# A change to a kernel

A Trainium2 kernel in raw Bass. Each change is traced through the code before it is run; then its result is given, and at the end why.

## The inputs

From the reference program:

~~~python
D_MODEL = 1024
BATCH = 1
SEQ = 256
DEPTH = 1
DEC_BATCH = 8
DEC_SEQ = 1
PAST_LEN = 2048
PAGE_SIZE = 128
N_META = 16
D_POOL = D_MODEL // 2
N_POOL_GROUPS = 4
POOL_GROUP = D_POOL // N_POOL_GROUPS
POOL_WINDOWS = (2, 4, 8, 16)
POOL_BUF = max(POOL_WINDOWS) - 1
D_CONV = D_MODEL // 2
CONV_WIDTH = 3
CONV_BUF = CONV_WIDTH - 1
D_IN_PROJ = D_POOL + 3 * D_CONV + 2 * D_MODEL
N_EXPERTS = 32
TOP_K = 4
D_FF = D_MODEL
SWIGLU_LIMIT = 7.0
SWIGLU_ALPHA = 1.702
MOE_BLOCK = 128
RMS_EPS = 1e-5
kernel_name = 'hybrid_pool_shortconv_moe_step'
_drawn_inputs = setup_inputs
def setup_inputs(seed: int = 0) -> dict:
    key = jax.random.key(seed)
    ks = jax.random.split(key, 24)
    n = jax.random.normal
    f32 = jnp.float32
    return {
        'x_prompt': n(ks[0], (BATCH, SEQ, D_MODEL), f32),
        'x_sample': n(ks[1], (DEC_BATCH, DEC_SEQ, D_MODEL), f32),
        'state_pool': n(ks[2], (DEPTH, DEC_BATCH, POOL_BUF, D_POOL), f32),
        'state_conv': n(ks[3], (DEPTH, DEC_BATCH, CONV_BUF, D_CONV), f32),
        'meta_tokens': n(ks[4], (N_META, D_MODEL), f32),
        'g_mix': 1.0 + 0.01 * n(ks[5], (DEPTH, D_MODEL), f32),
        'w_in': n(ks[6], (DEPTH, D_MODEL, D_IN_PROJ), f32) * D_MODEL ** -0.5,
        'w_pool_grp': n(ks[7], (DEPTH, N_POOL_GROUPS, POOL_GROUP, POOL_GROUP), f32) * POOL_GROUP ** -0.5,
        'pool_scale': 1.0 + 0.02 * n(ks[8], (DEPTH, D_POOL), f32),
        'w_pool_up': n(ks[9], (DEPTH, D_POOL, D_MODEL), f32) * D_POOL ** -0.5,
        'w_conv': n(ks[10], (DEPTH, CONV_WIDTH, D_CONV), f32) * CONV_WIDTH ** -0.5,
        'w_conv_out': n(ks[11], (DEPTH, D_CONV, D_MODEL), f32) * D_CONV ** -0.5,
        'w_o': n(ks[12], (DEPTH, D_MODEL, D_MODEL), f32) * D_MODEL ** -0.5,
        'g_ffn': 1.0 + 0.01 * n(ks[13], (DEPTH, D_MODEL), f32),
        'w_router': n(ks[14], (DEPTH, D_MODEL, N_EXPERTS), f32) * D_MODEL ** -0.5,
        'b_router': 0.01 * n(ks[15], (DEPTH, N_EXPERTS), f32),
        'w_gu': n(ks[16], (DEPTH, N_EXPERTS, D_MODEL, 2 * D_FF), f32) * D_MODEL ** -0.5,
        'b_gu': 0.01 * n(ks[17], (DEPTH, N_EXPERTS, 2 * D_FF), f32),
        'w_down': n(ks[18], (DEPTH, N_EXPERTS, D_FF, D_MODEL), f32) * D_FF ** -0.5,
        'b_down': 0.01 * n(ks[19], (DEPTH, N_EXPERTS, D_MODEL), f32),
        'g_final': 1.0 + 0.01 * n(ks[20], (D_MODEL,), f32),
    }
def setup_inputs(seed=0):
    import zlib
    import numpy as np
    out = dict(_drawn_inputs(seed))
    spreads = {}
    factors = {'b_gu': 8.0, 'b_down': 8.0, 'g_final': 5.868}
    for name, (base, spread) in spreads.items():
        noise = np.random.default_rng([zlib.crc32(name.encode()), seed]).standard_normal(out[name].shape)
        drawn = base * np.exp(spread * noise) if base else spread * noise
        out[name] = __import__('jax').numpy.asarray(drawn.astype(out[name].dtype))
    for name, factor in factors.items():
        out[name] = (out[name] * factor).astype(out[name].dtype)
    return out
~~~

## The kernel

This version passes the check below. Parts that the changes do not touch are left out, as marked.

~~~python
from contextlib import ExitStack
import concourse.bass as bass
from concourse import mybir
ALU = mybir.AluOpType
ACT = mybir.ActivationFunctionType
AXX = mybir.AxisListType.X
F32 = mybir.dt.float32
F32R = mybir.dt.float32r
BF16 = mybir.dt.bfloat16
I32 = mybir.dt.int32
U32 = mybir.dt.uint32
P = 128
D = 1024
KT = D // P
HALF = 512
CH = HALF // P
META, PROMPT, SAMPLE = 16, 256, 8
TOK = PROMPT + SAMPLE
COLS = META + TOK
# ... lines 20 to 23 left out
SLOTS = 64
# ... lines 25 to 32 left out
WIN_SLOTS = 6
# ... lines 34 to 48 left out
def build(nc, x_prompt, x_sample, state_pool, state_conv, meta_tokens, g_mix, w_in, w_pool_grp, pool_scale,
          w_pool_up, w_conv, w_conv_out, w_o, g_ffn, w_router, b_router, w_gu, b_gu, w_down, b_down, g_final,
          y_prompt, y_sample, new_pool_prompt, new_conv_prompt, new_pool_sample, new_conv_sample):
    with ExitStack() as ctx:
        def sb(name, shape, dt=F32):
            return ctx.enter_context(nc.sbuf_tensor(name, shape, dt))
        def sem(name):
            return ctx.enter_context(nc.semaphore(name))
        with nc.sbuf_tensor("win_low", [P, WIN_SLOTS, 2 * D], F32R) as win_low, \
                nc.sbuf_tensor("win_high", [P, 2, 2 * D], F32R) as win_high, \
                nc.sbuf_tensor("h_high", [P, KT, COLS], F32R) as h_high, \
                nc.sbuf_tensor("values", [P, 10880 - KT * COLS], F32), \
                nc.sbuf_tensor("cb_high", [P, CH, TOK], F32R) as cb_high, \
                nc.sbuf_tensor("pa_low", [P, CH, TOK], F32R) as pa_low, \
                nc.sbuf_tensor("cb_low", [P, CH, TOK], F32R) as cb_low, \
                nc.sbuf_tensor("between", [P, 14336 - 10880 - 3 * CH * TOK], F32), \
                nc.sbuf_tensor("pa_high", [P, CH, TOK], F32R) as pa_high, \
                nc.sbuf_tensor("end_of_ring", [P, 8 * 2 * D - 14336 - CH * TOK], F32), \
                nc.sbuf_tensor("h_low", [P, KT, COLS], F32R) as h_low, \
                nc.sbuf_tensor("rest_of_half", [P, CH * D - KT * COLS], F32), \
                nc.sbuf_tensor("pool_low", [P, CH, D], F32R) as pool_low:
            pass
        with nc.sbuf_tensor("first_slots", [P, 4, 2 * D], F32), \
                nc.sbuf_tensor("wo_high_1", [P, KT, HALF], F32R) as wo_high_1, \
                nc.sbuf_tensor("wo_low_1", [P, KT, HALF], F32R) as wo_low_1, \
                nc.sbuf_tensor("second_slots", [P, 7, 2 * D], F32), \
                nc.sbuf_tensor("m_low", [P, KT, PROMPT], F32R) as m_low, \
                nc.sbuf_tensor("wo_low_0", [P, KT, HALF], F32R) as wo_low_0, \
                nc.sbuf_tensor("wo_high_0", [P, KT, HALF], F32R) as wo_high_0:
            pass
        gu_ring = sb("gu_ring", [P, 2 * KT, 2 * D])
        down_ring = sb("down_ring", [P, KT, D])
        Y = sb("Y", [P, NT, D])
        with nc.sbuf_tensor("m_high", [P, 7, HALF], F32R) as m_high:
            pass
        XP = sb("XP", [P, 7, D], BF16)
        work = sb("work", [P, 2112])
        table = sb("table", [P, E, 2 * NT])
        bias_gu = sb("bias_gu", [P, E, 2, CH, 2])
        ident = sb("ident", [P, P])
        slot_no = sb("slot_no", [P, 2 * SLOTS])
        pick = sb("pick", [P, NT, SLOTS], BF16)
        first_scale = sb("first_scale", [P, 1])
        pick_twice = sb("pick_twice", [P, NT, 2 * SLOTS])
        XgT = sb("XgT", [P, KT, SLOTS])
        with nc.sbuf_tensor("below", [P, P], F32) as below:
            pass
        with nc.sbuf_tensor("junk", [P, 2 * NT * P], BF16) as junk, \
                nc.sbuf_tensor("before_spread", [P, NT * P], F32) as before_spread:
            pass
        spread = sb("spread", [P, NT, P], F32R)
        spread_last = sb("spread_last", [P, NT, P], F32R)
        slot_gate = sb("slot_gate", [P, 1])
        slot_gate_last = sb("slot_gate_last", [P, 1])
        actT = sb("actT", [P, CH, 2, SLOTS])
        with nc.sbuf_tensor("rest_high", [P, HALF], F32) as rest_high, \
                nc.sbuf_tensor("rest_low", [P, HALF], F32) as rest_low:
            pass
        tail_rows = rest_high
        y_high = sb("y_high", [P, HALF], F32R)
        y_low = sb("y_low", [P, HALF], F32R)
        params = sb("params", [P, 32])
        cur = sb("cur", [P, NT])
        cur_back = sb("cur_back", [P, 2 * NT])
        stat = sb("stat", [P, 4, NT])
        more_sb = sb("more_sb", [P, 1], I32)
        PS = ctx.enter_context(nc.psum_tensor("PS", [P, 8, HALF], F32))
        hgu = work[:, 0:1024]
        sig = work[:, 1024:1536]
        act_last = work[:, HALF:2 * HALF].rearrange("p (j h s) -> p j h s", j=CH, h=2)
        poolT = work[:, 0:480].rearrange("p (c b r) -> p c b r", c=CH, r=PBUF)
        convT = work[:, 480:544].rearrange("p (c b r) -> p c b r", c=CH, r=CBUF)
        tails = sb("tails", [P, CH, TAILS])
        u_cols, cv_cols = tails[:, :, 0:PBUF + SAMPLE], tails[:, :, PBUF + SAMPLE:TAILS]
        scr_a = work[:, 1568:1840]
        scr_b = work[:, 1840:2112]
# ... lines 125 to 130 stand in the diff
        cT = low[:, 3360:4480].rearrange("p (k t) -> p k t", t=COLS)
        bT = low[:, 4480:5536].rearrange("p (k t) -> p k t", t=TOK)
        cvT = low[:, 5536:6656].rearrange("p (k t) -> p k t", t=COLS)
        gatesT = low[:, 6656:10880].rearrange("p (k t) -> p k t", t=TOK)
        pmT = low[:, 10880:11936].rearrange("p (k t) -> p k t", t=TOK)
        paT = low[:, 11936:12992].rearrange("p (k t) -> p k t", t=TOK)
        cbT = low[:, 12992:14048].rearrange("p (k t) -> p k t", t=TOK)
        mT = low[:, 14336:16384].rearrange("p (k t) -> p k t", t=PROMPT)
        bgu_rows = low[:, 6656:6656 + HALF]
        pool_rows = low[0:SAMPLE * PBUF, 8704:9216]
        conv_rows = low[0:SAMPLE * CBUF, 9216:9728]
        param_rows = low[0:16, 9728:9856]
        g_mix_rows = [work[32 * h:32 * h + 1, 0:HALF] for h in range(2)]
        one_rows = [work[32 * h:32 * h + 1, D:D + P] for h in range(2)]
        g_mix_all = PS[:, 0:2, :].rearrange("p h n -> p (h n)")
        gffn_rows = low[0:2, 9856:9856 + HALF]
        grp = low[:, 14336:14848].rearrange("p (g d) -> p g d", g=CH)
        done_mark = sb("done_mark", [P, 1])
        eps = sb("eps", [P, 1])
        samp_second = sb("samp_second", [SAMPLE, HALF], BF16)
        XN1 = low[:, 10880:13952].rearrange("p (t n) -> p t n", t=NT)
        samp_stage = work[0:SAMPLE, 0:D]
        wr = sb("wr", [P, KT, E])
        br_all = sb("br_all", [P, E])
        bdown_rows = [Y[at:at + E, 2, :] for at in BD_AT]
        GT = [[work[BD_AT[(t + h) % NT]:BD_AT[(t + h) % NT] + E, 1536 + P * h:1536 + P * h + P] for h in range(2)]
              for t in range(NT)]
        rests = {(2, 0): rest_high[:], (2, 1): rest_low[:],
                 (0, 0): actT[:].rearrange("p j h s -> p (j h s)"), (0, 1): XgT[:].rearrange("p k s -> p (k s)"),
                 (1, 0): rest_high[:], (1, 1): rest_low[:]}
        early = [pick_twice[:].rearrange("p t s -> p (t s)"), before_spread[:]]
        taken = [0, 0]
        def route(where, n):
            at = taken[where]
            taken[where] += n
            assert taken[where] <= NT * P
            return early[where][:, at:at + n]
# ... lines 168 to 170 left out
        pick_first = route(1, SLOTS)
# ... lines 172 to 183 left out
        wo_half = [down_ring[:, 0:CH, :].rearrange("p a b -> p (a b)").rearrange("p (k n) -> p k n", k=KT),
# ... lines 185 to 190 left out
        pool_up = down_ring[:, CH:2 * CH, :]
# ... lines 192 to 216 left out
        first_part = sem("first_part")
        first_rest = sem("first_rest")
# ... lines 219 to 246 left out
        pooled = sem("pooled")
        summed = sem("summed")
        m_rounded = sem("m_rounded")
        m_split = sem("m_split")
        wo_rounded = sem("wo_rounded")
        wo_split = sem("wo_split")
        wo_high_read = [sem(f"wo_high_read{h}") for h in range(2)]
        wo_low_read = sem("wo_low_read")
        gated = sem("gated")
        mixed = sem("mixed")
        wo_done = sem("wo_done")
        samp_staged = sem("samp_staged")
        resid = sem("resid")
        x2_turned = sem("x2_turned")
        x2_kept = sem("x2_kept")
        wr_ready = sem("wr_ready")
        counted = sem("counted")
        pick_early = sem("pick_early")
        scale_ready = sem("scale_ready")
        logits_done = sem("logits_done")
        shifted = sem("shifted")
        exped = sem("exped")
        mask_ready = sem("mask_ready")
        ranks = sem("ranks")
        gt_turned = sem("gt_turned")
        gt_kept = sem("gt_kept")
        bias_done = sem("bias_done")
        bias_added = sem("bias_added")
        more_ready = sem("more_ready")
        stored = sem("stored")
        gu_landed = [sem(f"gu_landed{s}") for s in range(KT)]
        beside_landed = sem("beside_landed")
        next_landed = sem("next_landed")
        down_landed = [sem(f"down_landed{h}") for h in range(2)]
        gu_used = sem("gu_used")
        down_used = sem("down_used")
        pick_ready = sem("pick_ready")
# ... lines 284 to 289 stand in the diff
        spread_ready = sem("spread_ready")
        gate_kept = sem("gate_kept")
        up_kept = sem("up_kept")
        gate_turned = sem("gate_turned")
        up_turned = sem("up_turned")
        cur_ready = sem("cur_ready")
        back_ready = sem("back_ready")
        g_biased = sem("g_biased")
        g_ready = sem("g_ready")
        u_biased = sem("u_biased")
        u_ready = sem("u_ready")
        sig_ready = sem("sig_ready")
        gu_product = sem("gu_product")
        act_ready = sem("act_ready")
        high_ready = sem("high_ready")
        low_ready = sem("low_ready")
        scattered = sem("scattered")
        added = sem("added")
        last_landed = [sem(f"last_landed{q}") for q in range(CH)]
        gfin_landed = sem("gfin_landed")
        fin = sem("fin")
        block = ctx.enter_context(nc.Block())
        def h_pieces(h):
            return [h[:, 4 * q:4 * q + 4, META + P * t:META + P * t + P] for t in range(2) for q in range(2)] + \
                [h[:, :, COLS - SAMPLE:COLS], h[:, :, 0:META]]
        def turned_pieces():
            last = PS[:, 3, 0:KT * (SAMPLE + META)].rearrange("p (k t) -> p k t", k=KT)
            return [PS[:, 4 + q, :].rearrange("p (k t) -> p k t", k=CH) for q in range(4)] + \
                [last[:, :, 0:SAMPLE], last[:, :, SAMPLE:SAMPLE + META]]
        def first_column(n):
            return (0, NEAR, META, NEAR)[n // 4] if n < 16 else META
        def z_evacuated(pe, n):
            if n < 12:
                pe.wait_ge(z_kept, n + 1)
            elif n < 16:
                pe.wait_ge(cv_done, n - 11)
            else:
                pe.wait_ge(z_kept, n - 3)
        @block.sync
        def _(sp):
            for t in range(2):
                sp.dma_start(Y[:, t, :], x_prompt[0, P * t:P * t + P, :]).then_inc(x_landed[t], 16)
# ... lines 332 to 354 left out
            def load_first_rows(e, rows, js, signal):
                src = w_down[0, e, 0:HALF, :].rearrange("(p j) n -> p j n", j=CH)
                sp.dma_start(rows, src[:, js, :]).then_inc(signal, 16)
            load_first_rows(0, down_beside[:], slice(0, 2), beside_landed)
# ... lines 359 to 366 left out
                sp.dma_start(gu_ring[:, KT * parity + k, :],
                             w_gu[0, e, HALF * h:HALF * h + HALF, :].rearrange("(p r) n -> p r n", r=CH)[:, r, :]
                             ).then_inc(gu_landed[CH * parity + k // 2], 16)
            def load_gu(e, parity, m):
                h, q = divmod(m, 2)
                src = w_gu[0, bass.ds(e, 1), HALF * h:HALF * h + HALF, :].rearrange("a (p q r) n -> (a p) q (r n)", q=2, r=2)
                sp.dma_start(gu_ring[:, KT * parity + 2 * m:KT * parity + 2 * m + 2, :].rearrange("p s n -> p (s n)"),
                             src[:, q, :]).then_inc(gu_landed[CH * parity + m], 16)
            def load_half(e, parity, h):
                src = w_gu[0, bass.ds(e, 1), HALF * h:HALF * h + HALF, :].rearrange("a (p r) n -> (a p) (r n)", r=CH)
                at = KT * parity + CH * h
                sp.dma_start(gu_ring[:, at:at + CH, :].rearrange("p s n -> p (s n)"), src
                             ).then_inc(gu_landed[CH * parity + 2 * h], 16)
                sp.sem_inc(gu_landed[CH * parity + 2 * h + 1], 16)
            def load_down(e, h, dynamic):
                rows = slice(HALF * h, HALF * h + HALF)
                src = w_down[0, bass.ds(e, 1), rows, :].rearrange("a (p j) n -> (a p) (j n)", j=CH) \
                    if dynamic else w_down[0, e, rows, :].rearrange("(p j) n -> p (j n)", j=CH)
                sp.dma_start(down_ring[:, CH * h:CH * h + CH, :].rearrange("p j n -> p (j n)"), src
                             ).then_inc(down_landed[h], 16)
            load_wo(0)
            load_wo(1)
            load_row(1, 1, 0)
            sp.wait_ge(cb_ready, 4)
            for k in (1, 2):
                load_row(1, 1, k)
            sp.wait_ge(branches, 4)
            for k in (0, 2):
                load_row(0, 0, k)
            sp.wait_ge(branches, 8)
            for k in (1, 3):
                load_row(0, 0, k)
            sp.wait_ge(mixed, 8)
            for k in (3, 4, 5, 6):
                load_row(1, 1, k)
            sp.wait_ge(wo_high_read[0], 1)
            sp.wait_ge(wo_split, 2)
# ... lines 404 to 410 stand in the diff
                load_row(0, 0, 4 + j)
            load_row(1, 1, 7)
            sp.wait_ge(wo_low_read, 1)
# ... lines 414 to 419 stand in the diff
                    load_down(e, h, True)
            def item_gu(i, e, parity, chunks=range(CH)):
                for m in chunks:
                    sp.wait_ge(gu_used, 8 * i + (2 * m - 14))
                    load_gu(e, parity, m)
            def item_half(i, e, parity, halves=range(2)):
                for h in halves:
                    sp.wait_ge(gu_used, 8 * i + (4 * h - 12))
                    load_half(e, parity, h)
            for k in range(2):
                sp.wait_ge(gu_used, k + 1)
                load_row(2, 0, k)
            item_gu(2, 2, 0, (1, 2, 3))
            item_gu(3, 3, 1)
            sp.wait_ge(down_used, 2)
            load_first_rows(1, down_ring[:, 2:4, :], slice(2, 4), down_landed[0])
            sp.wait_ge(down_used, 4)
            load_down(1, 1, False)
            item_half(4, 4, 0)
            item_down(2, 2)
            with sp.Fori(0, AHEAD - 1) as pair:
                i = sp.snap(2 * pair + 3)
                e1 = sp.snap(2 * pair + 4)
                e2 = sp.snap(2 * pair + 5)
                e3 = sp.snap(2 * pair + 6)
                item_half(i + 2, e2, 1)
                item_down(i, i)
                item_half(i + 3, e3, 0)
                item_down(i + 1, e1)
            first, second = (0,), (1,)
            i = 2 * AHEAD + 1
            item_half(i + 2, i + 2, 1, first)
            item_down(i, i)
            with sp.Fori(0, HALVED) as pair:
                i = sp.snap(2 * pair + (2 * AHEAD + 2))
                e1 = sp.snap(2 * pair + (2 * AHEAD + 3))
                e2 = sp.snap(2 * pair + (2 * AHEAD + 4))
# ... lines 457 to 493 left out
                        item_down(before + 1, e0)
                        item_gu(before + 2, e1, 1)
            sp.wait_ge(gu_used, more * (8 * E) + 8 * (E - 1))
            for q in range(CH):
                h, j = q // 2, 2 * (q % 2)
                sp.dma_start(down_last[:, 2 * q:2 * q + 2, :],
                             w_down[0, E - 1, HALF * h:HALF * h + HALF, :].rearrange("(p j) n -> p j n", j=CH
                                                                                     )[:, j:j + 2, :]
                             ).then_inc(last_landed[q], 16)
            sp.dma_start(g_fin_all, g_final.rearrange("(a n) -> a n", a=1).to_broadcast([P, D])
                         ).then_inc(gfin_landed, 16)
            for t in range(2):
                sp.wait_ge(fin, t + 1)
                sp.dma_start(y_prompt[0, t * P:(t + 1) * P, :], Y[:, t, :]).then_inc(stored, 16)
            sp.wait_ge(fin, 3)
            sp.dma_start(y_sample[:, 0, :], Y[0:SAMPLE, 2, :]).then_inc(stored, 16)
            sp.wait_ge(stored, 16 * 9)
        @block.gpsimd
        def _(pool):
            nc.gpsimd.memset(ident[:], 0.0).then_inc(consts, 1)
            nc.gpsimd.memset(below[:], 1.0).then_inc(consts, 1)
            nc.gpsimd.memset(table[:], -1.0).then_inc(consts, 1)
            nc.gpsimd.iota(scr_a.bitcast(I32)[:, 0:2 * SLOTS], pattern=[[0, 2], [1, SLOTS]], base=0,
                           channel_multiplier=0).then_inc(consts, 1)
            pool.wait_ge(consts, 4)
            nc.gpsimd.memset(table[:, :, NT:2 * NT], 0.0).then_inc(consts, 1)
            nc.gpsimd.affine_select(out=ident[:], in_=ident[:], compare_op=ALU.not_equal, fill=1.0, base=0,
                                    pattern=[[-1, P]], channel_multiplier=1).then_inc(consts, 1)
            nc.gpsimd.affine_select(out=below[:], in_=below[:], compare_op=ALU.is_gt, fill=0.0, base=0,
                                    pattern=[[1, P]], channel_multiplier=-1).then_inc(consts, 1)
            nc.gpsimd.tensor_copy(slot_no[:], scr_a.bitcast(I32)[:, 0:2 * SLOTS]).then_inc(consts, 1)
            def first_chunk(block):
                return block.rearrange("p (k n) -> p k n", k=KT)[:, :, 0:P]
            pool.wait_ge(win_landed[0], 16)
            nc.gpsimd.tensor_copy(first_chunk(win_high[:, 0, :]), first_chunk(gu_ring[:, 0, :])).then_inc(win_first, 1)
            for k in range(KT):
                pool.wait_ge(m_rounded, k + 1)
# ... lines 531 to 536 stand in the diff
                act.dma_start(g_mix_rows[h], g_mix[:, HALF * h:HALF * h + HALF]).then_inc(gmix_landed, 16)
            act.dma_start(Y[0:SAMPLE, 2, :], x_sample[:, 0, :]).then_inc(x_landed[2], 16)
            act.dma_start(Y[SAMPLE:SAMPLE + META, 2, :], meta_tokens).then_inc(x_landed[2], 16)
            nc.scalar.preload_act_table(ACT.Sqrt)
            def sum_squares(t, rows, squares):
                nc.scalar.activation(squares, Y[rows, t, :], ACT.Square,
                                     accum_out=stat[rows, 0, t:t + 1]).then_inc(squared, 1)
            act.wait_ge(dve, 5)
            for t in range(NT):
                rows = slice(0, P if t < 2 else SAMPLE + META)
                act.wait_ge(x_landed[t], 16 if t < 2 else 32)
                sum_squares(t, rows, XN1[rows, t, :])
                act.wait_ge(squared, t + 1)
                nc.scalar.activation(stat[rows, 2, t:t + 1], stat[rows, 0, t:t + 1], ACT.Sqrt, scale=1.0 / D,
                                     bias=eps[rows, :]).then_inc(rooted, 1)
            def by_chunk(block, half):
                return block.rearrange("p (k n) -> p k n", k=KT)[:, :, P * half:P * half + P]
            def round_half(half):
                act.wait_ge(win_landed[0], 16)
                nc.scalar.activation(by_chunk(win_high[:, 0, :], half), by_chunk(gu_ring[:, 0, :], half),
                                     ACT.Copy).then_inc(win_rounded, 1)
            def round_block(b):
                act.wait_ge(win_landed[b % WIN_SLOTS], 16 * (b // WIN_SLOTS + 1))
                if b >= 2:
                    act.wait_ge(z_done, 2 * (b - 2) + 2)
                nc.scalar.activation(win_high[:, b % 2, :], gu_ring[:, b % WIN_SLOTS, :],
                                     ACT.Copy).then_inc(win_rounded, 1)
            def round_up(half):
                act.wait_ge(up_landed, 16)
                nc.scalar.activation(pool_high[:, 2 * half:2 * half + 2, :], pool_up[:, 2 * half:2 * half + 2, :],
                                     ACT.Copy).then_inc(up_rounded, 1)
            def round_convout(half):
                act.wait_ge(convout_landed[half], 16)
                nc.scalar.activation(conv_high[:, half, :], conv_out[:, half, :], ACT.Copy).then_inc(convout_rounded, 1)
            def keep_z(n):
                if n < 12:
                    dst = (uT, cT[:, :, NEAR:COLS], bT)[n // 4]
# ... lines 574 to 633 left out
            def root(n, t, squares):
                rows = slice(0, P if t < 2 else SAMPLE)
# ... lines 636 to 639 left out
            def half_squares(n, t, h):
                rows = slice(0, P if t < 2 else SAMPLE)
                if h:
                    act.wait_ge(meaned, 1 + ORDER.index(t))
                nc.scalar.activation(junk[rows, 0:HALF], Y[rows, t, HALF * h:HALF * h + HALF], ACT.Square,
                                     accum_out=stat[rows, 0, t:t + 1]).then_inc(squared, 1)
            def half_root(n, t):
                rows = slice(0, P if t < 2 else SAMPLE)
# ... lines 648 to 650 left out
            def part(n, t, h):
                rows = slice(0, P if t < 2 else SAMPLE)
                cols = slice(HALF * h, HALF * h + HALF)
                dst = XP[:, t, cols] if t < 2 else XP[0:SAMPLE, 6, cols]
                nc.scalar.activation(dst, Y[rows, t, cols], ACT.Copy, scale=stat[rows, 3, t:t + 1]
                                     ).then_inc(first_part, 1)
            def next_part(n, t, h):
                rows = slice(0, P if t < 2 else SAMPLE)
                cols = slice(HALF * h, HALF * h + HALF)
# ... lines 660 to 671 left out
            act.wait_ge(resid, 1)
# ... lines 673 to 676 left out
            act.wait_ge(resid, 2)
            half_squares(2, 0, 0)
            act.wait_ge(resid, 3)
# ... lines 680 to 683 left out
            act.wait_ge(resid, 4)
# ... lines 685 to 698 left out
            act.wait_ge(resid, 5)
# ... lines 700 to 768 left out
        def _(pe):
            mm = nc.tensor.matmul
            pe.wait_ge(gmix_landed, 32)
            pe.wait_ge(dve, 2)
            for h in range(2):
                last = mm(PS[:, h, :], one_rows[h], g_mix_rows[h], start=True, stop=True)
            last.then_inc(gmix_spread, 1)
            pe.wait_ge(consts, 8)
            def warm(n):
                for _ in range(n):
                    mm(PS[:, 2, 0:P], ident[:], ident[:], start=True, stop=True)
# ... lines 780 to 810 left out
            for n in range(NCHUNK):
# ... lines 812 to 820 left out
                def product(k, part, first, final):
                    w, h = parts[part]
                    return mm(PS[:, n % 4, 0:COLS - lo], w[:, k, P * (n % 2):P * (n % 2) + P], h[:, k, lo:COLS],
# ... lines 824 to 837 left out
                if n == 23:
# ... lines 839 to 841 left out
                    for g in range(CH):
                        mm(PS[:, 4 + g, 0:TOK], grp[:, g, :], pmT[:, g, :], start=True, stop=True
                           ).then_inc(grp_done, 1)
            def branch(n, m, of, weights, values):
                parts = tuple(zip(weights, values))
                for k in range(CH):
                    for part, (w, x) in enumerate(parts):
                        last = mm(PS[:, 4 + n % 4, 0:TOK], of(w, k, m), x[:, k, :],
# ... lines 850 to 869 left out
            def out_highs(t, h, ks=range(KT)):
                for k in ks:
                    pe.wait_ge(wo_rounded, 2 * h + k // 4 + 1)
                    pe.wait_ge(m_rounded, k + 1)
                    mm(PS[:, 2 * t + h, :], m_high_of(k)[:, t, :], wo_high[h][:, k, :], start=(k == 0), stop=False)
                    pe.wait_ge(m_split, k + 1)
                    last = mm(PS[:, 2 * t + h, :], m_low[:, k, P * t:P * t + P], wo_high[h][:, k, :],
                              start=False, stop=False)
                return last
            def out_lows(t, h, ks=range(KT)):
                for k in ks:
                    pe.wait_ge(wo_split, 2 * h + k // 4 + 1)
                    last = mm(PS[:, 2 * t + h, :], m_high_of(k)[:, t, :], wo_low[h][:, k, :], start=False,
# ... lines 883 to 886 left out
            def by_row(rows, t, k):
                m, q = divmod(k, CH)
                return Y[0:rows, t, HALF * m:HALF * m + HALF].rearrange("t (p r) -> t r p", r=CH)[:, q, :]
            def turn_samples():
                for k in range(KT):
                    last = nc.tensor.transpose(PS[:, 4, SAMPLE * k:SAMPLE * k + SAMPLE], by_row(SAMPLE, 2, k),
                                               ident[0:SAMPLE, 0:SAMPLE])
                last.then_inc(x2_turned, 1)
            def turn_rows(t, h):
                for k in range(CH):
                    last = nc.tensor.transpose(PS[:, TURN_BANKS[t][h], P * k:P * k + P], by_row(P, t, CH * h + k),
                                               ident[:])
                last.then_inc(x2_turned, 1)
            def route_rows(t, ks=range(KT)):
                rows = P if t < 2 else SAMPLE
                for k in ks:
                    last = mm(PS[0:rows, LOGIT_BANKS[t], E * t:E * t + 2 * E].rearrange("p (c e) -> p c e", c=2),
# ... lines 904 to 907 left out
            def count(at, lhsT, t, start, stop):
                return mm(PS[:, RANK_BANKS[at] if at < NT else COUNT_BANK, E * at:E * at + E], lhsT, mask_small[:, t, :], start=start, stop=stop)
# ... lines 910 to 914 left out
            def fill_early():
                mm(PS[:, 1, :].rearrange("p (c n) -> p c n", c=CH), ones[:], ones[:].unsqueeze(1).to_broadcast([P, CH, P]),
                   start=True, stop=True)
            def fill(n):
                for _ in range(n):
                    mm(PS[:, 1, :], ones[:], XP[:, 0, 0:HALF], start=True, stop=True)
# ... lines 921 to 925 left out
            for k in range(KT):
                for q in range(4):
                    last = mm(PS[32 * q:32 * q + SAMPLE, 4, 0:256], mT_samp[:, k, :],
# ... lines 929 to 933 left out
            pe.wait_ge(resid, 1)
# ... lines 935 to 942 left out
            pe.wait_ge(resid, 2)
            turn_rows(0, 0)
            out_highs(1, 1, range(2, 4)).then_inc(wo_high_read[1], 1)
            pe.wait_ge(resid, 3)
# ... lines 947 to 950 left out
            pe.wait_ge(resid, 4)
            turn_rows(0, 1)
            out_highs(1, 1, range(6, 8)).then_inc(wo_high_read[1], 1)
            out_lows(1, 1, range(0, 4)).then_inc(wo_low_read, 1)
            pe.wait_ge(x2_kept, 4)
            route_rows(0)
            out_lows(1, 1, range(4, 8))
            route_rows(1, range(0, 4))
            pe.wait_ge(mask_ready, 2)
            count(0, ones[:], 2, True, False)
            count(0, below_small[:], 0, False, True).then_inc(ranks, 1)
            pe.wait_ge(pick_early, 1)
            pe.wait_ge(resid, 5)
            turn_rows(1, 1)
            turn_tails()
            fill_early()
            pe.wait_ge(x2_kept, 5)
            route_rows(1, range(4, 8))
            def first_rows(k):
                return PS[:, FIRST_BANKS[k // CH], SLOTS * (k % CH):SLOTS * (k % CH) + SLOTS]
            def gather_parts(k, parts, first, final, rows=None):
                m, q = divmod(k, CH)
                for n, (part, t) in enumerate(parts):
                    last = mm(rows if rows is not None else PS[:, 5, SLOTS * k:SLOTS * k + SLOTS],
                              XP[:, part, HALF * m:HALF * m + HALF].rearrange("t (p r) -> t r p", r=CH)[:, q, :],
                              pick[:, t, :], start=(first and n == 0), stop=(final and n == len(parts) - 1))
                return last
            pe.wait_ge(third_part, 4)
            pe.wait_ge(pick_early, 2)
            for k in range(KT):
                gather_parts(k, ((0, 0), (2, 0), (4, 0), (6, 2)), k % CH == 0, False, first_rows(k))
            fill_early()
            pe.wait_ge(mask_ready, 3)
            count(1, ones[:], 2, True, False)
            count(1, ones[:], 0, False, False)
            count(1, below_small[:], 1, False, True).then_inc(ranks, 1)
            for n, t in enumerate(ORDER):
                last = count(3, ones[:], t, n == 0, n == NT - 1)
            last.then_inc(counted, 1)
# ... lines 990 to 996 stand in the diff
                pe.wait_ge(mask_ready, 4)
                for t in range(NT):
                    rows = P if t < 2 else SAMPLE
                    last = nc.tensor.transpose(PS[0:E, 4, P * t:P * t + rows], G[0:rows, t, :], ident[0:rows, 0:rows])
                last.then_inc(gt_turned, 1)
            def gather():
                for k in range(KT):
                    last = gather_parts(k, ((0, 0), (2, 0), (4, 0), (1, 1), (3, 1), (5, 1), (6, 2)), True, True)
                last.then_inc(gathered, 1)
            def scatter(t, way=spread, bank=6):
                halves = [(h, slice(SLOTS * h, SLOTS * h + SLOTS)) for h in range(2)]
                for h, rows in halves:
                    mm(PS[:, bank + h, :], way[rows, t, :], y_high[rows, :], start=True, stop=False)
                for h, rows in halves:
                    last = mm(PS[:, bank + h, :], way[rows, t, :], y_low[rows, :], start=False, stop=True)
                last.then_inc(scattered, 1)
            def bias_products(t):
                for h in range(2):
                    last = mm(PS[:, BIAS_BANKS[t] + h, :], GT[t][h],
                              bdown_rows[(t + h) % NT][:, HALF * h:HALF * h + HALF], start=True, stop=True)
                last.then_inc(bias_done, 1)
            def scatter_item(i, t):
                if t == 0:
                    pe.wait_ge(low_ready, i + 1)
                pe.wait_ge(added, 3 * i + (t + 1))
                scatter(t)
            def gate_up(i, u, landed, two_before):
                by_halves = type(i) is int and i == 0
                pe.wait_ge(*((first_half_ready, 1) if by_halves else (xg_ready, i + 1)))
                for k in range(KT):
                    if by_halves and k == CH:
                        pe.wait_ge(xg_ready, 1)
                    if k % 2 == 0:
                        by_row = 16 if k == 0 and u == 0 and two_before is not None else 0
                        pe.wait_ge(gu_landed[CH * u + k // 2], landed + by_row)
                    w = gu_ring[:, KT * u + k, :]
                    for b in range(2):
                        for h in range(2):
                            last = mm(PS[SLOTS * h:SLOTS * h + SLOTS, b, :], XgT[:, k, :],
# ... lines 1036 to 1040 left out
            def way_back(i, bank=4):
# ... lines 1042 to 1044 left out
                for t in range(NT):
                    last = mm(PS[:, bank, NT * P:NT * P + 1], pick_twice[:, t, :], cur_back[:, NT + t:NT + t + 1],
                              start=(t == 0), stop=(t == NT - 1))
                last.then_inc(spread_turned, 1)
            def down(i, weights=down_ring, landed=None, bank=4, before=None, acts=actT[:], beside=False):
# ... lines 1050 to 1053 left out
                for f in range(KT):
# ... lines 1055 to 1059 left out
                    for h in range(2):
                        last = mm(PS[SLOTS * h:SLOTS * h + SLOTS, bank, :], acts[:, f % 4, f // 4, :],
# ... lines 1062 to 1065 left out
                        if f == 1:
                            pe.wait_ge(low_ready, before + 1)
                        scatter(f // 2, spread, LAST_BANKS[f // 2])
            def turn(i):
                pe.wait_ge(gate_kept, i + 1)
                by_j = hgu.rearrange("s (b p j) -> s b j p", b=2, j=CH)
                for j in range(CH):
                    last = nc.tensor.transpose(PS[:, 2, P * j:P * j + P], by_j[:, 0, j, :], ident[:])
                last.then_inc(gate_turned, 1)
                pe.wait_ge(up_kept, i + 1)
                for j in range(CH):
                    last = nc.tensor.transpose(PS[:, 3, P * j:P * j + P], by_j[:, 1, j, :], ident[:])
                last.then_inc(up_turned, 1)
            def item(i, u, landed, before=None, two_before=None, biases=False):
                gate_up(i, u, landed, two_before)
                if before is not None:
                    way_back(before)
                if biases:
                    pe.wait_ge(gt_kept, 2 * NT + 2)
                    pe.wait_ge(late_landed, 80)
                    bias_products(0)
                    pe.wait_ge(gate_kept, i + 1)
                    pe.wait_ge(up_kept, i + 1)
                    bias_products(1)
                pe.wait_ge(pick_ready, i + 2)
                gather()
                if biases:
                    pe.wait_ge(bias_added, 1)
                    bias_products(2)
                if before is not None:
                    down(before, beside=(type(before) is int and before == 0))
                turn(i)
            gate_up(0, 0, 32, None)
            turn_gates()
            pe.wait_ge(pick_ready, 2)
            pe.wait_ge(third_part, 6)
# ... lines 1102 to 1108 stand in the diff
            with pe.Fori(0, more * (E // 2) + (E // 2 - 2)) as pair:
                item(2 * pair + 2, 0, 16 * pair + 48, 2 * pair + 1, 2 * pair)
                item(2 * pair + 3, 1, 16 * pair + 48, 2 * pair + 2, 2 * pair + 1)
            def from_end(n):
                return more * E + (E - n)
            last, before, two_before = from_end(1), from_end(2), from_end(3)
            landed = more * (8 * E) + (8 * E + 16)
            item(before, 0, landed, two_before, from_end(4))
            gate_up(last, 1, landed, two_before)
            way_back(before)
            turn(last)
            down(before)
            way_back(last, 5)
            pe.wait_ge(added, more * (3 * E) + (3 * (E - 3) + 4))
            down(last, down_last, last_landed, 5, before, act_last)
            pe.wait_ge(low_ready, last + 1)
            for t in range(NT):
                pe.wait_ge(added, more * (3 * E) + (3 * (E - 2) + t + 2))
                scatter(t, spread_last, LAST_BANKS[t])
        @block.vector
        def _(v):
            tt, ts, stt = nc.vector.tensor_tensor, nc.vector.tensor_scalar, nc.vector.scalar_tensor_tensor
            count = [0]
            def step(ins):
                count[0] += 1
                ins.then_inc(dve, 1)
                v.wait_ge(dve, count[0])
            def mark(ins):
                count[0] += 1
                ins.then_inc(dve, 1)
            def done():
                v.wait_ge(dve, count[0])
            for h in range(2):
                mark(nc.vector.memset(one_rows[h], 1.0))
            mark(nc.vector.memset(stat[:], 1.0))
            mark(nc.vector.memset(eps[:], EPS))
# ... lines 1145 to 1158 left out
            for t in range(NT):
                rows = slice(0, P if t < 2 else SAMPLE + META)
# ... lines 1161 to 1164 left out
                stt(XN1[rows, t, :], Y[rows, t, :], stat[rows, 3, t:t + 1], g_mix_all[rows, :], ALU.mult,
# ... lines 1166 to 1182 left out
            def up_rest(half):
                v.wait_ge(up_rounded, half + 1)
                rows = slice(2 * half, 2 * half + 2)
# ... lines 1186 to 1279 left out
            def wo_rest(h, j):
                v.wait_ge(wo_done, 1)
                v.wait_ge(wo_rounded, 2 * h + j + 1)
                ks = slice(4 * j, 4 * j + 4)
                tt(wo_low[h][:, ks, :], wo_half[h][:, ks, :], wo_high[h][:, ks, :].bitcast(F32), ALU.subtract
                   ).then_inc(wo_split, 1)
            def residual(t, h):
                if t < 2:
                    v.wait_ge(wo_done, 2 * h + t + 2)
                    cols = slice(HALF * h, HALF * h + HALF)
                    tt(Y[:, t, cols], PS[:, 2 * t + h, :], Y[:, t, cols], ALU.add).then_inc(resid, 1)
                else:
                    v.wait_ge(samp_staged, 4)
                    tt(Y[0:SAMPLE, 2, :], samp_stage, Y[0:SAMPLE, 2, :], ALU.add).then_inc(resid, 1)
            def half_mean(n, t):
                rows = slice(0, P if t < 2 else SAMPLE)
                v.wait_ge(squared, NT + (1, 3, 4)[n])
                ts(stat[rows, 1, t:t + 1], stat[rows, 0, t:t + 1], 1.0 / D, EPS, ALU.mult, ALU.add).then_inc(meaned, 1)
            def norm(n, t):
                rows = slice(0, P if t < 2 else SAMPLE)
# ... lines 1300 to 1302 left out
            def keep_rest(n, t, h):
                rows = slice(0, P if t < 2 else SAMPLE)
                cols = slice(HALF * h, HALF * h + HALF)
                src = XP[:, t, cols] if t < 2 else XP[0:SAMPLE, 6, cols]
                v.wait_ge(first_part, n + 1)
                stt(rests[(t, h)][rows, :], Y[rows, t, cols], stat[rows, 3, t:t + 1], src, ALU.mult, ALU.subtract
                    ).then_inc(first_rest, 1)
            def keep_third(n, t, h):
                rows = slice(0, P if t < 2 else SAMPLE)
                cols = slice(HALF * h, HALF * h + HALF)
# ... lines 1313 to 1322 left out
            def top_mask(n, t):
                rows = slice(0, P if t < 2 else SAMPLE)
# ... lines 1325 to 1332 left out
            def place(t):
                rows = slice(0, P if t < 2 else SAMPLE)
# ... lines 1335 to 1381 left out
            stt(pick_first, slot_no[:, 0:SLOTS], PS[:, RANK_BANKS[1], E:E + 1],
                first_scale[:].to_broadcast([P, SLOTS]), ALU.is_equal, ALU.mult).then_inc(pick_ready, 1)
            def keep_gathered(count):
                v.wait_ge(gathered, count)
# ... lines 1386 to 1390 left out
            for h, (wait, signal) in enumerate(((first_gathered, first_half_ready), (gathered, xg_ready))):
                ks = slice(CH * h, CH * h + CH)
# ... lines 1393 to 1401 left out
            def make_pick(i):
                nc.vector.tensor_copy(cur[:], of_expert(i)[:, 0:NT]).then_inc(cur_ready, 1)
                v.wait_ge(cur_ready, i)
                v.wait_ge(gathered, i)
# ... lines 1406 to 1425 left out
            for t in range(NT):
                rows = slice(0, P if t < 2 else SAMPLE)
# ... lines 1428 to 1438 left out
            def add_rows(i, t, bank=6):
                rows = slice(0, P if t < 2 else SAMPLE)
                v.wait_ge(scattered, 3 * i + (t + 1))
                tt(Y[rows, t, :].rearrange("p (h n) -> p h n", h=2), PS[rows, bank:bank + 2, :],
                   Y[rows, t, :].rearrange("p (h n) -> p h n", h=2), ALU.add).then_inc(added, 1)
            def add_bias(t):
                rows = slice(0, P if t < 2 else SAMPLE)
                v.wait_ge(bias_done, t + 1)
                tt(Y[rows, t, :].rearrange("p (h n) -> p h n", h=2), PS[rows, BIAS_BANKS[t]:BIAS_BANKS[t] + 2, :],
                   Y[rows, t, :].rearrange("p (h n) -> p h n", h=2), ALU.add).then_inc(bias_added, 1)
# ... lines 1449 to 1514 left out
            for t in range(NT):
                rows = slice(0, P if t < 2 else SAMPLE)
# ... lines 1517 to 1519 left out
                stt(Y[rows, t, :], Y[rows, t, :], stat[rows, 3, t:t + 1], g_fin_all[rows, :], ALU.mult,
# ... lines 1521 to 1543 left out
~~~

## The check

Each version is built for the chip and then run in the instruction-level simulator with its race detector on. The run must end, and the outputs must be finite and agree with the reference within bounds. A version can fail by a data race, a semaphore race, a deadlock, NaN or inf, wrong values, a read of memory that it has not written, or a refusal by the build. The simulator fills memory that was never written with NaN and refuses most reads of bytes that still belong to an earlier tile. The race detector takes semaphore waits and drains, with what follows from them, as order. Queue order serves between TensorE's matmuls and transposes, except in the row-tile case below; on another engine it does not order a compute instruction's write after an earlier compute instruction's read, whatever the distance. It also counts as data races, when nothing orders them, two engines on one PSUM bank and 32-partition quadrant, reads included; two matmuls from different row tiles of one tiling mode into one bank and quadrant; and two Pool instructions in which different Q7 cores both read or both write the same 16 partitions, the cores being counted from each operand's start partition. A wait on an engine's compute instruction covers its earlier compute instructions. Most reads of SBUF or PSUM bytes last written under another tensor's name are refused, padding included.

## Change 1, to the kernel above

~~~diff
--- before.py
+++ after.py
@@ -125,6 +125,7 @@
         x2T = work[:, 0:KT * TOK].rearrange("p (k t) -> p k t", t=TOK)
         down_last = gu_ring[:, 0:4, :].rearrange("p s (k n) -> p (s k) n", k=2)
         down_beside = sb("down_beside", [P, 2, D])
+        dealt_rows = [down_ring[:, 1, HALF * h:HALF * h + HALF] for h in range(2)]
         g_fin_all = gu_ring[:, 4, 0:D]
         low = gu_ring[:, KT:2 * KT, :].rearrange("p k n -> p (k n)")
         uT = low[:, 2240:3360].rearrange("p (k t) -> p k t", t=COLS)
@@ -284,6 +285,7 @@
         twice_ready = sem("twice_ready")
         first_gathered = sem("first_gathered")
         first_half_ready = sem("first_half_ready")
+        rows_dealt = sem("rows_dealt")
         gathered = sem("gathered")
         xg_ready = sem("xg_ready")
         spread_turned = sem("spread_turned")
@@ -404,7 +406,7 @@
             load_down(0, 1, False)
             sp.wait_ge(wo_done, 3)
             load_first_rows(0, down_ring[:, 2:4, :], slice(2, 4), down_landed[0])
-            load_first_rows(1, down_ring[:, 0:2, :], slice(0, 2), next_landed)
+            load_first_rows(1, down_ring[:, 0:1, :], slice(0, 1), next_landed)
             for j in range(2):
                 sp.wait_ge(wo_high_read[1], j + 1)
                 sp.wait_ge(wo_split, 3 + j)
@@ -414,6 +416,8 @@
             load_row(0, 0, 6)
             sp.wait_ge(wo_done, 5)
             load_row(0, 0, 7)
+            sp.wait_ge(gathered, 1)
+            load_first_rows(1, down_ring[:, 1:2, :], slice(1, 2), next_landed)
             def item_down(i, e):
                 for h in range(2):
                     sp.wait_ge(down_used, 4 * i + (2 * h - 2))
@@ -531,6 +535,11 @@
                 nc.gpsimd.tensor_tensor(out=m_low[:, k, :].rearrange("p (t n) -> p t n", t=2),
                                         in0=mT[:, k, :].rearrange("p (t n) -> p t n", t=2),
                                         in1=m_high_of(k).bitcast(F32), op=ALU.subtract).then_inc(m_split, 1)
+            for h in range(2):
+                pool.wait_ge(resid, 3 + 2 * h)
+                nc.gpsimd.tensor_copy(dealt_rows[h].rearrange("t (r p) -> t r p", r=CH),
+                                      Y[:, 1, HALF * h:HALF * h + HALF].rearrange("t (p r) -> t r p", r=CH)
+                                      ).then_inc(rows_dealt, 1)
         @block.scalar
         def _(act):
             for h in range(2):
@@ -990,7 +999,9 @@
             fill(FILL[0])
             pe.wait_ge(pick_ready, 1)
             for k in range(KT):
-                last = mm(first_rows(k), by_row(P, 1, k), pick_first, start=False, stop=(k % CH == CH - 1))
+                pe.wait_ge(rows_dealt, k // CH + 1)
+                last = mm(first_rows(k), dealt_rows[k // CH][:, P * (k % CH):P * (k % CH) + P], pick_first,
+                          start=False, stop=(k % CH == CH - 1))
                 if k % CH == CH - 1:
                     last.then_inc((first_gathered, gathered)[k // CH], 1)
             def turn_gates():
@@ -1102,7 +1113,7 @@
             gather()
             turn(0)
             item(1, 1, 32, 0, biases=True)
-            pe.wait_ge(next_landed, 16)
+            pe.wait_ge(next_landed, 32)
             pe.wait_ge(bias_added, NT)
             pe.wait_ge(more_ready, 1)
             more = pe.value_load(more_sb[0:1, 0:1], min_val=0, max_val=ROUNDS - 1)
~~~

### Trace

1. The hunks in order.
 - `dealt_rows`: two F32 views of `down_ring` row 1, columns 0..511 and 512..1023.
 - `rows_dealt`: a new semaphore.
 - SP: the early load of expert 1 into `down_ring` rows 0:2 shrinks to row 0.
 - SP: after `load_row(0, 0, 7)` there is a wait on `gathered` 1, then the load of row 1. Both loads increment `next_landed`.
 - Pool: two `tensor_copy` from `Y[:, 1, ...]` into `dealt_rows`, waiting for `resid` 3 and 5, each incrementing `rows_dealt`.
 - PE: the eight matmuls with `pick_first` read `dealt_rows` instead of `by_row(P, 1, k)`, behind `rows_dealt` 1 and 2.
 - PE: `next_landed` 16 becomes 32.

2. Which bytes are `down_ring` row 1? The second alias block adds up in words: `first_slots` 8192, `wo_high_1` to 12288, `wo_low_1` to 16384, `second_slots` 14336 to 30720, `m_low` 2048 to 32768, `wo_low_0` to 36864, `wo_high_0` to 40960. `gu_ring` is 16*2048 = 32768 words, so `down_ring` rows 0..3 are `wo_low_0` and rows 4..7 are `wo_high_0`. Row 1 is words 1024..2047 of `wo_low_0`, its chunks k = 2 and 3. `wo_half[0]` also lies in rows 0:4. `h_low` (2240 words from 32768) covers part of row 1 too, but it belongs to the earlier projection.

3. Can Pool overwrite `wo_low_0` while PE still reads it? The readers are `out_lows(t, 0)`. The old load of row 1 stood behind `sp.wait_ge(wo_done, 3)`. Pool stands behind `resid` 3. `residual(t, h)` waits `wo_done` for 2h+t+2: 2 for (0,0), 3 for (1,0), 4 for (0,1), 5 for (1,1). The order of the residual calls is left out, but PE pairs `resid` 2 with `turn_rows(0, 0)`, 4 with `turn_rows(0, 1)` and 5 with `turn_rows(1, 1)`. Vector increments `resid` three times, and even if the third were (0,1), its wait of 4 would include `wo_done` 3. With the sample residual and (0,0) before it, the third can only be one of the waits at 3 or above. The Trainium skill's TensorE page states that matmuls complete in program order, so `wo_done` 3 covers both h = 0 readers. The chain PE → Vector → Pool orders the overwrite.

4. Does the first copy read a finished `Y[:, 1, 0:512]`? That needs residual (1,0) by `resid` 3. The visible pairing gives sample 1, (0,0) 2, (0,1) 4, (1,1) 5, and leaves (1,0) for 3. The second copy waits 5, the total of all five residuals, so it is safe whatever the order. The first rests on that elimination, since lines 1449 to 1514 are left out; `route_rows(1, range(0, 4))` standing between the waits for 4 and 5 agrees with it.

5. Who writes `Y[:, 1, :]` after the copies read it? `add_bias(1)` waits `bias_done` 2, `add_rows(i, 1)` waits `scattered`, and Vector's final `stt` into `Y[rows, t, :]` comes after them. PE issues both producers after `pe.wait_ge(rows_dealt, 2)`, met at k = 4. Pool's reads are therefore ordered before those Vector writes. The expert-bias rows are in `Y[..., 2, :]`, another tile.

6. Layout. The destination view "t (r p) -> t r p" puts element r*128+p; the source "t (p r) -> t r p" takes p*4+r, both [128, 4, 128]. For k = 0, PE reads columns 0..127 of `dealt_rows[0]`, which are Y columns 0, 4, 8, ..., the same as `by_row(P, 1, 0)`. For k = 5, h = 1, columns 128..255 are Y columns 513, 517, ...; `by_row` gives m = 1, q = 1, the same. For k = 7, columns 384..511 are q = 3. Values match and both operands stay F32.

7. Is every byte PE reads written under `down_ring`'s name? Copy 0 fills columns 0..511 and copy 1 fills 512..1023 on all 128 partitions. PE waits `rows_dealt` k//4+1: 1 for k = 0..3, 2 for k = 4..7. Nothing of `wo_low_0` remains in the read.

8. Pool legality. Both operands are in SBUF, F32, starting at partition 0, so core c touches partitions 16c..16c+15 in each. No Q7 overlap arises with the `m_low` subtractions, which also start at 0. The copies are the last Pool instructions, and each is waited for by semaphore. Only Pool increments `rows_dealt`.

9. Can the new load of row 1 race with PE's reads? For k = 7, `last.then_inc((first_gathered, gathered)[k // CH], 1)` raises `gathered` to 1, after all eight matmuls. SP waits for that value before the DMA. The Pool write is covered as well, since PE waited for it. The row 0 load is disjoint from row 1.

10. Does SP's new wait block anything PE needs before `gathered` 1? SP's next work after the load waits `gu_used` 1, which comes from `gate_up(0, ...)`, issued after the first products. Before the wait SP has already issued expert 0's rows, including `load_row(0, 0, 7)`. The copies depend on `resid` 5, hence `wo_done` 5, and PE itself has waited `resid` 5 earlier. No cycle appears.

11. `next_landed`: two DMAs of 16 each, with one wait at 32, the whole sum. Partial increments of either DMA cannot satisfy it, which answers the DMA page's warning about shared semaphores. `x_landed[2]` is used likewise. The first reader of expert 1's row 1 is `down(1)` inside the loop's first `item(2, 0, 48, 1, 0)`, after the wait. `down(0)` takes f = 0, 1 from `down_beside`; the old code already had expert 1 in rows 0:2 by then. The next overwrite, `item_down(2, 2)` with h = 0, waits `down_used` 6, which comes after `down(1)` has begun and so after the landing.

12. The moved load's shape: `src[:, 1:2, :]` against [128, 1, 1024], equal shapes, F32. One more semaphore and no more SBUF are taken.

13. Weighing: the riskiest access is Pool's write into row 1 over `wo_low_0`; `v.wait_ge(wo_done, 2 * h + t + 2)` ahead of `resid` closes it. The reload is closed by `sp.wait_ge(gathered, 1)`. The one residual doubt is the hidden residual order for the first copy, and the visible waits point one way. The version is expected to pass.

Verdict before the run: it passes the check (chance of passing: 90 in 100).

### Result

The version passed the check. It also gave the right result on a Trainium2 chip.

## Why change 1 passed

A near version failed with a data race:

~~~text
RaceCondition: Single-core race (core 0)
WRITE(rest_high) without proper synchronization with prior op WRITE(dealt_rows_0) which is Pool instruction #23, but this WRITE is only synchronized with Pool instructions through #22.
Prior Instruction I-754 :  PL TensorCopy wait:S[resid]>=3 out=[dt.float32@dealt_rows_0_set:[[512, 128], [1, 512]]] in=[dt.float32@Y_set+1024:[[3072, 128], [1, 4], [4, 128]]]  update:S[rows_dealt]++1
[cut]
~~~

From that version to this one:

~~~diff
--- before.py
+++ after.py
@@ -106,8 +106,4 @@
             pass
         tail_rows = rest_high
-        with nc.sbuf_tensor("dealt_rows_0", [P, HALF], F32) as dealt_rows_0, \
-                nc.sbuf_tensor("dealt_rows_1", [P, HALF], F32) as dealt_rows_1:
-            pass
-        dealt_rows = (dealt_rows_0, dealt_rows_1)
         y_high = sb("y_high", [P, HALF], F32R)
         y_low = sb("y_low", [P, HALF], F32R)
@@ -130,4 +126,5 @@
         down_last = gu_ring[:, 0:4, :].rearrange("p s (k n) -> p (s k) n", k=2)
         down_beside = sb("down_beside", [P, 2, D])
+        dealt_rows = [down_ring[:, 1, HALF * h:HALF * h + HALF] for h in range(2)]
         g_fin_all = gu_ring[:, 4, 0:D]
         low = gu_ring[:, KT:2 * KT, :].rearrange("p k n -> p (k n)")
@@ -410,5 +407,5 @@
             sp.wait_ge(wo_done, 3)
             load_first_rows(0, down_ring[:, 2:4, :], slice(2, 4), down_landed[0])
-            load_first_rows(1, down_ring[:, 0:2, :], slice(0, 2), next_landed)
+            load_first_rows(1, down_ring[:, 0:1, :], slice(0, 1), next_landed)
             for j in range(2):
                 sp.wait_ge(wo_high_read[1], j + 1)
@@ -420,4 +417,6 @@
             sp.wait_ge(wo_done, 5)
             load_row(0, 0, 7)
+            sp.wait_ge(gathered, 1)
+            load_first_rows(1, down_ring[:, 1:2, :], slice(1, 2), next_landed)
             def item_down(i, e):
                 for h in range(2):
@@ -539,5 +538,5 @@
             for h in range(2):
                 pool.wait_ge(resid, 3 + 2 * h)
-                nc.gpsimd.tensor_copy(dealt_rows[h][:].rearrange("t (r p) -> t r p", r=CH),
+                nc.gpsimd.tensor_copy(dealt_rows[h].rearrange("t (r p) -> t r p", r=CH),
                                       Y[:, 1, HALF * h:HALF * h + HALF].rearrange("t (p r) -> t r p", r=CH)
                                       ).then_inc(rows_dealt, 1)
@@ -1115,5 +1114,5 @@
             turn(0)
             item(1, 1, 32, 0, biases=True)
-            pe.wait_ge(next_landed, 16)
+            pe.wait_ge(next_landed, 32)
             pe.wait_ge(bias_added, NT)
             pe.wait_ge(more_ready, 1)
~~~

The exposed point is the storage for the Pool copies: it must be free from the first copy until the last matmul of the `pick_first` loop. In the near version, `dealt_rows_0` was allocated after the `rest_high`/`rest_low` block had been released, so it took the same bytes. The message shows a write of `rest_high` synchronised with Pool only through #22, while the copy is #23. Of the later write, the printed part of the message names only the buffer; the writer is likely Vector's `keep_rest`, or a user of `tail_rows`.

Here `dealt_rows` lies in `down_ring` row 1, whose earlier and later users are ordered. Before: the copy waits for `resid` 3. Only the sample and (0,0) residuals do not wait for `wo_done` 3 or above, so three residuals always include one that does. After: SP's `sp.wait_ge(gathered, 1)` precedes the DMA into row 1. The k = 7 matmul raises `gathered`, and PE had already waited for `rows_dealt` 2, so the reads and both copies are covered. The early load now takes row 0 only, and PE waits for `next_landed` 32, the sum of both loads.

The rule, from the check's text and the message, is that reuse of bytes by another engine needs a semaphore path. The PSUM page's statement that matmuls complete in program order supports the PE end. The chip run was also correct.

The trace in hindsight. Steps 3 and 9 decided it: the wait before row 1 is overwritten and the wait before it is reloaded. Step 2 is false in "covers part of row 1": `h_low` has 8*280 = 2240 words from the start of `down_ring`, so it covers all of row 1, words 1024 to 2047. This does not alter the finding.

Step 4's residual order came by elimination because the calls are left out; the correct result supports it. Step 4 is false in placing the calls in lines 1449 to 1514: Vector's `stt(pick_first, ...)` stands above those lines and reads ranks that PE counts only after `pe.wait_ge(resid, 5)`, so all five residual calls must lie in lines left out before it. Steps 10 and 11 rested on unprinted increments of `gu_used` and `down_used`, and on an unprinted use of `down_beside`; the pass settles these doubts for the simulator run, and the chip's right result agrees. The trace did not consider `rest_high`, which this version no longer shares with the copies.

To carry over. When a new staging buffer is laid over existing storage, list every other name on those bytes from the first copy to the last read, and find the semaphore path from the previous users and to the next writer. When its reload is split into two DMAs on one semaphore, recount the final wait to the full sum.
